# Ordering of the gathered-expert dot products in the PEER apply stage, beside the dense expert sweep

A Trainium2 kernel in raw Bass, reviewed for correctness before it was run.

## The reference

~~~python
import math
import jax, jax.numpy as jnp
from jax import lax
import numpy as np
D_MODEL = 1024
BATCH = 1
SEQ = 1024
DEPTH = 1
DEC_BATCH = 8
DEC_SEQ = 8
PAST_LEN = 1024
PAGE_SIZE = 128
H_M = 4
DH_M = D_MODEL // 2 // H_M
W_M = H_M * DH_M
H_S = 8
DH_S = D_MODEL // 2 // H_S
W_S = H_S * DH_S
N_IN = 4 * W_M + 2 * H_M + 3 * W_S
MLSTM_CHUNK = 64
SB_QBLOCK = 128
SB_BIAS_INIT = -7.0
GATE_SOFTCAP = 15.0
PEER_HEADS = 8
PEER_NKEYS = 128
PEER_NEXPERTS = PEER_NKEYS * PEER_NKEYS
PEER_DKEY = 256
PEER_TOPK = 16
PEER_BLOCK = 128
EPS = 1e-6
kernel_name = 'hymba_mlstm_stickbreak_peer_step'
def rmsnorm(x, g):
    x = x.astype(jnp.float32)
    return x * lax.rsqrt(jnp.mean(x * x, axis=-1, keepdims=True) + EPS) * g
def softcap(a):
    return GATE_SOFTCAP * jnp.tanh(a / GATE_SOFTCAP)
def split_proj(proj):
    sizes = (W_M, W_M, W_M, W_M, H_M, H_M, W_S, W_S, W_S)
    idx, acc = [], 0
    for s in sizes[:-1]:
        acc += s
        idx.append(acc)
    return jnp.split(proj, idx, axis=-1)
def mlstm_chunkwise(q, k, v, i_pre, logf, C0, n0, m0):
    Bn, Hn, T, d = q.shape
    L = math.gcd(T, MLSTM_CHUNK)
    nc = T // L
    def chunks(a):
        return jnp.moveaxis(a.reshape(a.shape[:2] + (nc, L) + a.shape[3:]), 2, 0)
    causal = jnp.tril(jnp.ones((L, L), dtype=bool))
    def step(carry, inp):
        C, n, m = carry
        qc, kc, vc, ic, fc = inp
        b = jnp.cumsum(fc, axis=-1)
        D = jnp.where(causal, b[..., :, None] - b[..., None, :] + ic[..., None, :], -jnp.inf)
        inter = b + m[..., None]
        mt = jnp.maximum(inter, jnp.max(D, axis=-1))
        w_intra = jnp.exp(D - mt[..., None])
        w_inter = jnp.exp(inter - mt)
        S = jnp.einsum('bhtd,bhsd->bhts', qc, kc) * w_intra
        num = w_inter[..., None] * jnp.einsum('bhvk,bhtk->bhtv', C, qc) + jnp.einsum('bhts,bhsv->bhtv', S, vc)
        dot = w_inter * jnp.einsum('bhk,bhtk->bht', n, qc) + jnp.sum(S, axis=-1)
        h = num / jnp.maximum(jnp.abs(dot), jnp.exp(-mt))[..., None]
        mL = mt[..., -1]
        decay = jnp.exp(b[..., -1:] - b + ic - mL[..., None])
        carry_scale = jnp.exp(b[..., -1] + m - mL)
        C_new = carry_scale[..., None, None] * C + jnp.einsum('bhs,bhsv,bhsk->bhvk', decay, vc, kc)
        n_new = carry_scale[..., None] * n + jnp.einsum('bhs,bhsk->bhk', decay, kc)
        return (C_new, n_new, mL), h
    (C, n, m), hs = lax.scan(step, (C0, n0, m0),
                             (chunks(q), chunks(k), chunks(v), chunks(i_pre), chunks(logf)))
    h = jnp.moveaxis(hs, 0, 2).reshape(Bn, Hn, T, d)
    return h, C, n, m
def stick_breaking(q, k, v, sb_bias, q_offset):
    Bn, Tq, Hn, d = q.shape
    Tk = k.shape[1]
    QB = math.gcd(Tq, SB_QBLOCK)
    nb = Tq // QB
    scale = d ** -0.5
    key_pos = jnp.arange(Tk)
    qb = jnp.moveaxis(q.reshape(Bn, nb, QB, Hn, d), 1, 0)
    bias = sb_bias.astype(jnp.float32)[None, :, None, None]
    def block(args):
        qblk, start = args
        q_pos = q_offset + start + jnp.arange(QB)
        visible = key_pos[None, :] < q_pos[:, None]
        z = jnp.einsum('bqhd,bkhd->bhqk', qblk, k) * scale + bias
        log_1m = jnp.where(visible, jax.nn.log_sigmoid(-z), 0.0)
        between = lax.cumsum(log_1m, axis=3, reverse=True) - log_1m
        A = jnp.where(visible, jnp.exp(jax.nn.log_sigmoid(z) + between), 0.0)
        return jnp.einsum('bhqk,bkhd->bqhd', A, v)
    out = lax.map(block, (qb, jnp.arange(nb) * QB))
    return jnp.moveaxis(out, 0, 1).reshape(Bn, Tq, Hn, d)
def peer(xf, w_query, sub_keys_a, sub_keys_b, expert_u, expert_v):
    T = xf.shape[0]
    qry = (xf @ w_query).reshape(T, PEER_HEADS, 2, PEER_DKEY // 2)
    sa = jnp.einsum('thd,nd->thn', qry[:, :, 0], sub_keys_a)
    sb = jnp.einsum('thd,nd->thn', qry[:, :, 1], sub_keys_b)
    va, ia = lax.top_k(sa, PEER_TOPK)
    vb, ib = lax.top_k(sb, PEER_TOPK)
    cand = (va[..., :, None] + vb[..., None, :]).reshape(T, PEER_HEADS, PEER_TOPK * PEER_TOPK)
    cand_idx = (ia[..., :, None] * PEER_NKEYS + ib[..., None, :]).reshape(T, PEER_HEADS, PEER_TOPK * PEER_TOPK)
    top_s, pos = lax.top_k(cand, PEER_TOPK)
    experts = jnp.take_along_axis(cand_idx, pos, axis=-1).reshape(T, PEER_HEADS * PEER_TOPK)
    gates = jax.nn.softmax(top_s.astype(jnp.float32), axis=-1).reshape(T, PEER_HEADS * PEER_TOPK)
    PB = math.gcd(T, PEER_BLOCK)
    nb = T // PB
    def block(args):
        xb, eb, gb = args
        act = jax.nn.gelu(jnp.einsum('tkd,td->tk', expert_u[eb], xb), approximate=False)
        return jnp.einsum('tk,tkd->td', gb * act, expert_v[eb])
    out = lax.map(block, (xf.reshape(nb, PB, D_MODEL), experts.reshape(nb, PB, -1), gates.reshape(nb, PB, -1)))
    return out.reshape(T, D_MODEL)
def decoder_layer(x, c, k_past, v_past, C0, n0, m0, q_offset, w_ada, b_ada, g_mix, g_ffn, w_in, b_gates,
                  g_q, g_k, sb_bias, g_head, w_out, w_query, sub_keys_a, sub_keys_b, expert_u, expert_v):
    Bn, T, _ = x.shape
    x = x.astype(jnp.float32)
    mod = jax.nn.silu(c.astype(jnp.float32)) @ w_ada + b_ada
    shift_a, scale_a, gate_a, shift_f, scale_f, gate_f = jnp.split(mod[:, None, :], 6, axis=-1)
    h = rmsnorm(x, g_mix) * (1.0 + scale_a) + shift_a
    mq, mk, mv, mo, mi, mf, sq, sk, sv = split_proj(h @ w_in)
    def heads_m(a):
        return a.reshape(Bn, T, H_M, DH_M).transpose(0, 2, 1, 3)
    i_pre = softcap(mi + b_gates[:H_M]).transpose(0, 2, 1)
    logf = jax.nn.log_sigmoid(softcap(mf + b_gates[H_M:])).transpose(0, 2, 1)
    hm, C, n, m = mlstm_chunkwise(heads_m(mq), heads_m(mk) * DH_M ** -0.5, heads_m(mv), i_pre, logf,
                                  C0.astype(jnp.float32), n0.astype(jnp.float32), m0.astype(jnp.float32))
    hm = rmsnorm(hm, g_head[:, None, :]).transpose(0, 2, 1, 3).reshape(Bn, T, W_M) * jax.nn.sigmoid(mo)
    q_s = rmsnorm(sq.reshape(Bn, T, H_S, DH_S), g_q)
    k_s = rmsnorm(sk.reshape(Bn, T, H_S, DH_S), g_k)
    v_s = sv.reshape(Bn, T, H_S, DH_S)
    if k_past is None:
        k_all, v_all = k_s, v_s
    else:
        k_all = jnp.concatenate([k_past.astype(jnp.float32), k_s], axis=1)
        v_all = jnp.concatenate([v_past.astype(jnp.float32), v_s], axis=1)
    hs = stick_breaking(q_s, k_all, v_all, sb_bias, q_offset).reshape(Bn, T, W_S)
    x = x + gate_a * (jnp.concatenate([hm, hs], axis=-1) @ w_out)
    hf = rmsnorm(x, g_ffn) * (1.0 + scale_f) + shift_f
    x = x + gate_f * peer(hf.reshape(Bn * T, D_MODEL), w_query, sub_keys_a, sub_keys_b,
                          expert_u, expert_v).reshape(Bn, T, D_MODEL)
    return x, k_s, v_s, C, n, m
def setup_inputs(seed: int = 0) -> dict:
    key = jax.random.key(seed)
    ks = jax.random.split(key, 32)
    n_pages = PAST_LEN // PAGE_SIZE
    n_pool = (DEC_BATCH * n_pages * 5 + 3) // 4
    nrm = jax.random.normal
    f32 = jnp.float32
    page_table = jax.random.permutation(ks[0], n_pool)[:DEC_BATCH * n_pages].reshape(DEC_BATCH, n_pages).astype(jnp.int32)
    f_bias = jnp.linspace(3.0, 6.0, H_M)[None, :] + 0.1 * nrm(ks[1], (DEPTH, H_M), f32)
    i_bias = 0.1 * nrm(ks[2], (DEPTH, H_M), f32)
    return {
        'x_prompt': nrm(ks[3], (BATCH, SEQ, D_MODEL), f32),
        'x_sample': nrm(ks[4], (DEC_BATCH, DEC_SEQ, D_MODEL), f32),
        'cache_sb_k': nrm(ks[5], (DEPTH, n_pool, PAGE_SIZE, H_S, DH_S), f32),
        'cache_sb_v': nrm(ks[6], (DEPTH, n_pool, PAGE_SIZE, H_S, DH_S), f32),
        'state_mlstm_C': 0.3 * nrm(ks[7], (DEPTH, DEC_BATCH, H_M, DH_M, DH_M), f32),
        'state_mlstm_n': 0.3 * nrm(ks[8], (DEPTH, DEC_BATCH, H_M, DH_M), f32),
        'state_mlstm_m': nrm(ks[9], (DEPTH, DEC_BATCH, H_M), f32),
        'page_table': page_table,
        'c_prompt': nrm(ks[10], (BATCH, D_MODEL), f32),
        'c_sample': nrm(ks[11], (DEC_BATCH, D_MODEL), f32),
        'w_ada': nrm(ks[12], (DEPTH, D_MODEL, 6 * D_MODEL), f32) * D_MODEL ** -0.5,
        'b_ada': 0.02 * nrm(ks[13], (DEPTH, 6 * D_MODEL), f32),
        'norm_mix_g': 1.0 + 0.02 * nrm(ks[14], (DEPTH, D_MODEL), f32),
        'norm_ffn_g': 1.0 + 0.02 * nrm(ks[15], (DEPTH, D_MODEL), f32),
        'w_in': nrm(ks[16], (DEPTH, D_MODEL, N_IN), f32) * D_MODEL ** -0.5,
        'b_gates': jnp.concatenate([i_bias, f_bias], axis=-1),
        'qnorm_g': 1.0 + 0.02 * nrm(ks[17], (DEPTH, H_S, DH_S), f32),
        'knorm_g': 1.0 + 0.02 * nrm(ks[18], (DEPTH, H_S, DH_S), f32),
        'sb_bias': SB_BIAS_INIT + 0.3 * nrm(ks[26], (DEPTH, H_S), f32),
        'mlstm_head_g': 1.0 + 0.02 * nrm(ks[19], (DEPTH, H_M, DH_M), f32),
        'w_out': nrm(ks[20], (DEPTH, D_MODEL, D_MODEL), f32) * D_MODEL ** -0.5,
        'w_query': nrm(ks[21], (DEPTH, D_MODEL, PEER_HEADS * PEER_DKEY), f32) * D_MODEL ** -0.5,
        'sub_keys_a': nrm(ks[22], (DEPTH, PEER_NKEYS, PEER_DKEY // 2), f32) * (PEER_DKEY // 2) ** -0.5,
        'sub_keys_b': nrm(ks[23], (DEPTH, PEER_NKEYS, PEER_DKEY // 2), f32) * (PEER_DKEY // 2) ** -0.5,
        'expert_u': nrm(ks[24], (DEPTH, PEER_NEXPERTS, D_MODEL), f32) * D_MODEL ** -0.5,
        'expert_v': 0.5 * nrm(ks[25], (DEPTH, PEER_NEXPERTS, D_MODEL), f32),
    }
def reference(x_prompt, x_sample, cache_sb_k, cache_sb_v, state_mlstm_C, state_mlstm_n, state_mlstm_m,
              page_table, c_prompt, c_sample, w_ada, b_ada, norm_mix_g, norm_ffn_g, w_in, b_gates,
              qnorm_g, knorm_g, sb_bias, mlstm_head_g, w_out, w_query, sub_keys_a, sub_keys_b, expert_u, expert_v):
    bp = x_prompt.shape[0]
    bs = x_sample.shape[0]
    past_len = page_table.shape[1] * cache_sb_k.shape[2]
    yp, ys = x_prompt, x_sample
    kp_l, vp_l, Cp_l, np_l, mp_l = [], [], [], [], []
    ks_l, vs_l, Cs_l, ns_l, ms_l = [], [], [], [], []
    for l in range(DEPTH):
        lw = (w_ada[l], b_ada[l], norm_mix_g[l], norm_ffn_g[l], w_in[l], b_gates[l], qnorm_g[l],
              knorm_g[l], sb_bias[l], mlstm_head_g[l], w_out[l], w_query[l], sub_keys_a[l], sub_keys_b[l],
              expert_u[l], expert_v[l])
        C0 = jnp.zeros((bp, H_M, DH_M, DH_M), jnp.float32)
        n0 = jnp.zeros((bp, H_M, DH_M), jnp.float32)
        m0 = jnp.zeros((bp, H_M), jnp.float32)
        yp, kp, vp, Cp, np_, mp = decoder_layer(yp, c_prompt, None, None, C0, n0, m0, 0, *lw)
        k_past = cache_sb_k[l][page_table].reshape(bs, past_len, H_S, DH_S)
        v_past = cache_sb_v[l][page_table].reshape(bs, past_len, H_S, DH_S)
        ys, ks_, vs_, Cs, ns, ms = decoder_layer(ys, c_sample, k_past, v_past, state_mlstm_C[l],
                                                 state_mlstm_n[l], state_mlstm_m[l], past_len, *lw)
        kp_l.append(kp.astype(cache_sb_k.dtype)); vp_l.append(vp.astype(cache_sb_v.dtype))
        Cp_l.append(Cp); np_l.append(np_); mp_l.append(mp)
        ks_l.append(ks_.astype(cache_sb_k.dtype)); vs_l.append(vs_.astype(cache_sb_v.dtype))
        Cs_l.append(Cs); ns_l.append(ns); ms_l.append(ms)
    y_prompt = yp.astype(x_prompt.dtype)
    y_sample = ys.astype(x_sample.dtype)
    k_prompt = jnp.stack(kp_l)
    v_prompt = jnp.stack(vp_l)
    C_prompt = jnp.stack(Cp_l)
    n_prompt = jnp.stack(np_l)
    m_prompt = jnp.stack(mp_l)
    k_sample = jnp.stack(ks_l)
    v_sample = jnp.stack(vs_l)
    C_sample = jnp.stack(Cs_l)
    n_sample = jnp.stack(ns_l)
    m_sample = jnp.stack(ms_l)
    return (y_prompt, y_sample, k_prompt, v_prompt, C_prompt, n_prompt, m_prompt,
            k_sample, v_sample, C_sample, n_sample, m_sample)
_drawn_inputs = setup_inputs
def setup_inputs(seed=0):
    import zlib
    import numpy as np
    out = dict(_drawn_inputs(seed))
    spreads = {}
    factors = {'qnorm_g': 25.63,
     'knorm_g': 8.989,
     'mlstm_head_g': 11.286,
     'norm_ffn_g': 3.171,
     'sb_bias': 3.842}
    for name, (base, spread) in spreads.items():
        noise = np.random.default_rng([zlib.crc32(name.encode()), seed]).standard_normal(out[name].shape)
        drawn = base * np.exp(spread * noise) if base else spread * noise
        out[name] = __import__('jax').numpy.asarray(drawn.astype(out[name].dtype))
    for name, factor in factors.items():
        out[name] = (out[name] * factor).astype(out[name].dtype)
    return out
~~~

## The kernel before

This version failed with a data race:

~~~text
RaceCondition: Single-core race (core 0)
WRITE(e_junk) without proper synchronization with prior op WRITE(e_junk) which is DVE instruction #2532, but this WRITE is only synchronized with DVE instructions through #2531.
Prior Instruction I-25690 : DVE TENSOR_TENSOR_REDUCE wait:S[pick_u_in0]>=16 out=[dt.bfloat16@e_junk_set:[[1024, 128], [1, 1024]], dt.float32@pick_dot_set:[[16, 128], [1, 1]]] in=[dt.float32@pick_u_set:[[5120, 128], [1, 1024]], dt.float32@x_rows_set:[[1024, 128], [1, 1024]], 0, 1] isa_opcode=174 verify=True op_name=TENSOR_TENSOR_REDUCE rd1_en=True subdim=0 shape=CustomDveShape.TTSS imm2=0.0 row=1 perf_max=0 stateful=False 
Current Instruction I-25695 : DVE TENSOR_TENSOR_REDUCE wait:S[pick_u_in1]>=16 out=[dt.bfloat16@e_junk_set:[[1024, 128], [1, 1024]], dt.float32@pick_dot_set+1:[[16, 128], [1, 1]]] in=[dt.float32@pick_u_set+1024:[[5120, 128], [1, 1024]], dt.float32@x_rows_set:[[1024, 128], [1, 1024]], 0, 1] isa_opcode=174 verify=True op_name=TENSOR_TENSOR_REDUCE rd1_en=True subdim=0 shape=CustomDveShape.TTSS imm2=0.0 row=1 perf_max=0 stateful=False 
~~~

Parts that the change does not touch are left out, as marked.

~~~python
from contextlib import ExitStack
import numpy as np
import concourse.bass as bass
from concourse import mybir
ALU = mybir.AluOpType
ACT = mybir.ActivationFunctionType
AX = mybir.AxisListType
F32 = mybir.dt.float32
BF16 = mybir.dt.bfloat16
I32 = mybir.dt.int32
U32 = mybir.dt.uint32
ds = bass.ds
P = 128
D = 1024
KD = D // P
SEQ = 1024
NT = SEQ // P
NB = 8
SQ = 8
NS = NB * SQ
PAST = 1024
PAGE = 128
NPG = PAST // PAGE
HM, DM = 4, 128
HS, DS = 8, 64
WM, WS = HM * DM, HS * DS
NIN = 4 * WM + 2 * HM + 3 * WS
TT = SEQ + NS
CAP = 15.0
EPS = 1e-6
HIDE = -1e30
PH, NK, DK, TK = 8, 128, 128, 16
NE = NK * NK
KX = PH * TK
HT = 32
NGA = 4
TD = TT - NGA * P
EXP_LN = "natural_log_exp_and_others"
# ... lines 39 to 45 left out
def build(nc, io):
    ctx = ExitStack()
    with ctx:
        scopes = [(ctx, [])]
        def sem(name):
            scope, held = scopes[-1]
            held.append(scope.enter_context(nc.semaphore(name)))
            return held[-1]
        def pool_dma_sem(name):
            return ctx.enter_context(nc.semaphore(name))
# ... lines 56 to 77 left out
        def dram(name, shape, dt=F32):
            return nc.dram_tensor(name, shape, dt, kind="Internal").ap()
# ... lines 80 to 86 left out
        with outer:
            def sbo(name, shape, dt=F32):
                return outer.enter_context(nc.sbuf_tensor(name, shape, dt))
# ... lines 90 to 94 left out
            with nc.sbuf_tensor("w_in_sb", [P, KD, NIN], F32) as w_in_sb:
# ... lines 96 to 98 left out
            with nc.sbuf_tensor("cols", [P, NT + 1, P], F32) as cols, \
                 nc.sbuf_tensor("bm_rows", [HM, TT], F32) as bm_rows, \
                 nc.sbuf_tensor("carry_all", [P, HM, NT + NB], F32) as carry_all:
# ... lines 102 to 104 left out
                with nc.sbuf_tensor("hcat_s", [P, D], F32) as hcat_s:
# ... lines 106 to 109 left out
        with nc.sbuf_tensor("XT", [P, KD, TD], F32) as XT, \
             nc.sbuf_tensor("ids", [P, NGA, KX], I32) as ids, \
             nc.sbuf_tensor("pick_gates", [P, NGA, KX], F32) as pick_gates:
# ... lines 113 to 115 left out
def modulation(nc, io, sem, pool_dma_sem, signal, reached, prime, mod_d, ident, w_in_sb, w_in_loaded, **_):
    NC_, CH = 6 * D // 512, 512
    NBUF = 3
    with ExitStack() as ctx:
        sb = lambda n, s, d=F32: ctx.enter_context(nc.sbuf_tensor(n, s, d))
        ps = lambda n, s, d=F32: ctx.enter_context(nc.psum_tensor(n, s, d))
        R = 1 + NB
# ... lines 123 to 222 left out
def projection(nc, io, sem, signal, reached, prime, mod_d, mix_d, sq_d, ident, w_in_sb, w_in_loaded, gate_rows, **_):
    with ExitStack() as ctx:
        sb = lambda n, s, d=F32: ctx.enter_context(nc.sbuf_tensor(n, s, d))
        ps = lambda n, s, d=F32: ctx.enter_context(nc.psum_tensor(n, s, d))
# ... lines 227 to 438 left out
def gates(nc, io, sem, signal, reached, ident, gate_rows, cols, bm_rows, carry_all, sel_head, **_):
    NCH = NT + NB
    with ExitStack() as ctx:
        sb = lambda n, s, d=F32: ctx.enter_context(nc.sbuf_tensor(n, s, d))
        ps = lambda n, s, d=F32: ctx.enter_context(nc.psum_tensor(n, s, d))
# ... lines 444 to 532 left out
def prompt_mix(nc, io, sem, signal, reached, prime, mod_d, mix_d, sq_d, x1_d, ident, cols, bm_rows, carry_all,
               sel_head, **_):
    V1 = DM + 1
    with ExitStack() as ctx:
        sb = lambda n, s, d=F32: ctx.enter_context(nc.sbuf_tensor(n, s, d))
        ps = lambda n, s, d=F32: ctx.enter_context(nc.psum_tensor(n, s, d))
# ... lines 539 to 544 left out
        KT = sb("KT", [P, HS // 2, SEQ])
        V = sb("V", [P, NT, WS])
# ... lines 547 to 551 left out
        QT = sb("QT", [P, HS // 2, P])
# ... lines 553 to 559 left out
        A, AT = sb("A", [P, 2, SEQ]), sb("AT", [P, 2, NT, P])
# ... lines 561 to 937 left out
def sample_mlstm(nc, io, sem, signal, reached, mix_d, ident, cols, bm_rows, carry_all, sel_head, hcat_s, **_):
    V1, NBH = DM + 1, NB * HM
    with ExitStack() as ctx:
        sb = lambda n, s, d=F32: ctx.enter_context(nc.sbuf_tensor(n, s, d))
        ps = lambda n, s, d=F32: ctx.enter_context(nc.psum_tensor(n, s, d))
# ... lines 943 to 948 left out
        C = sb("s_C", [P, NBH, DM])
        CT = sb("s_CT", [P, NBH, V1])
# ... lines 951 to 1129 left out
def sample_attention(nc, io, sem, pool_dma_sem, signal, reached, prime, mod_d, sq_d, x1_d, ident, hcat_s, **_):
    G, TK_ = NB // 2, PAST + SQ
    with ExitStack() as ctx:
        sb = lambda n, s, d=F32: ctx.enter_context(nc.sbuf_tensor(n, s, d))
        ps = lambda n, s, d=F32: ctx.enter_context(nc.psum_tensor(n, s, d))
# ... lines 1135 to 1139 left out
        KT = sb("a_KT", [P, 4, 2, TK_])
# ... lines 1141 to 1154 left out
        A = sb("a_A", [P, TK_])
# ... lines 1156 to 1397 left out
def routing(nc, io, sem, signal, reached, prime, mod_d, x1_d, XT, G_d, hf_d, ids, pick_gates, **_):
    NG, GT, NS_ = 4, 8, 3
    LOW = -3e38
    LAST = NT
    rows = lambda k: P if k < NT else NS
    groups = lambda k: rows(k) // GT if k >= NGA else 0
    with ExitStack() as ctx:
        sb = lambda n, s, d=F32: ctx.enter_context(nc.sbuf_tensor(n, s, d))
        ps = lambda n, s, d=F32: ctx.enter_context(nc.psum_tensor(n, s, d))
# ... lines 1407 to 1746 left out
def apply(nc, io, sem, pool_dma_sem, mod_d, x1_d, XT, G_d, hf_d, ids, pick_gates, **_):
    NBK, NU, NW, NY, GA = 8, 3, 9, 4, 4
    NCH = 2
    CW = TD // NCH
    NBLK = NK // NBK
    UNITS = NCH * KD
    NGU, NGV, PB, LAG = 5, 4, 8, 12
    PICKS = NGA * KX
    with ExitStack() as ctx:
        sb = lambda n, s, d=F32: ctx.enter_context(nc.sbuf_tensor(n, s, d))
        ps = lambda n, s, d=F32: ctx.enter_context(nc.psum_tensor(n, s, d))
        ident = sb("e_ident", [P, P])
        YT = sb("YT", [P, KD, TD])
# ... lines 1760 to 1763 left out
        W = sb("e_W", [P, NW, TD])
# ... lines 1765 to 1773 left out
        u_turned, u_kept, h_out, h_act, weighed, y_out, y_added = (sem(f"e_{n}") for n in ("u_turned", "u_kept", "h_out", "h_act", "weighed", "y_out", "y_added"))
        gate_in, gate_s_in, x1_in = sem("e_gate_in"), sem("e_gate_s_in"), [sem(f"e_x1_in{i}") for i in range(2)]
        f_out, f_read, f_done, f_kept = sem("f_out"), sem("f_read"), sem("f_done"), [sem(f"f_kept{i}") for i in range(2)]
        pu_in, pv_in = [pool_dma_sem(f"pick_u_in{i}") for i in range(NGU)], [pool_dma_sem(f"pick_v_in{i}") for i in range(NGV)]
        xg_in, xr_in, y_kept = pool_dma_sem("x_rows_in"), pool_dma_sem("x1_rows_in"), pool_dma_sem("y_rows_kept")
        dotted, acted, spent, y_set = sem("dotted"), sem("acted"), sem("spent"), sem("y_set")
        block = ctx.enter_context(nc.Block())
        u_rows = io["expert_u"][0].rearrange("(a b) d -> a b d", b=P)
        v_rows = io["expert_v"][0].rearrange("(a b) d -> a b d", b=P)
        cols = lambda n: slice(n * CW, (n + 1) * CW)
        ND = NT + 1 - NGA
        rows = lambda k: P if k < ND - 1 else NS
        chunk_of = lambda k: (k * P + rows(k) - 1) // CW
        fin_x, fin_y, fin_g = lambda k: gu[:, k % 2, :], lambda k: gv[:, k % 2, :], gu[0:NS, 2, :]
        picks_by = lambda a: min(2 * (a + 1) + UNITS * (max(a - 1, 0) // NBK), PICKS)
        def store(sp, k):
            sp.wait_ge(f_done, k + 1)
            dst = io["y_sample"].rearrange("b q d -> (b q) d") if k == ND - 1 else io["y_prompt"][0, (NGA + k) * P:(NGA + k + 1) * P, :]
            sp.dma_start(dst, fin_x(k)[0:rows(k), :]).then_inc(f_kept[k % 2], 16)
        @block.sync
        def _(sp):
            load_rows(sp, gate[:, :], mod_d, 5 * D, False).then_inc(gate_in, 16)
            def load_v(b, t):
                if b >= 1 and t == 0:
                    sp.wait_ge(y_out, UNITS * b)
                sp.dma_start(v[:, t, :], v_rows[b * NBK + t]).then_inc(v_in[t], 16)
            for a in range(NK):
                b, t = divmod(a, NBK)
                if a >= NU:
                    sp.wait_ge(u_turned, 2 * (a - NU + 1))
                sp.dma_start(u[:, a % NU, :], u_rows[a]).then_inc(u_in[a % NU], 16)
                if a % GA == 0:
                    i = a // GA
                    if i >= 2:
                        sp.wait_ge(weighed, NCH * GA * (i - 1))
                    sp.dma_start(g[:, i % 2, :, :, :], G_d[:, :, a:a + GA, :].rearrange("q b a t -> b q a t")).then_inc(g_in[i % 2], 16)
                if 4 <= t < NBK:
                    load_v(b, 2 * (t - 4))
                    load_v(b, 2 * (t - 4) + 1)
            sp.wait_ge(spent, PICKS)
            load_rows(sp, fin_g, mod_d, 5 * D, True).then_inc(gate_s_in, 16)
            for k in range(ND):
                if k >= 2:
                    sp.wait_ge(f_kept[k % 2], 16 * (k // 2))
                sp.dma_start(fin_x(k)[0:rows(k), :], x1_d[(NGA + k) * P:(NGA + k) * P + rows(k), :]).then_inc(x1_in[k % 2], 16)
                if k >= 1:
                    store(sp, k - 1)
            store(sp, ND - 1)
            for i in range(2):
                sp.wait_ge(f_kept[i], 16 * len(range(i, ND, 2)))
        @block.gpsimd
        def _(pool):
            pool.memset(ident[:, :], 0.0)
            pool.drain()
            pool.affine_select(out=ident[:, :], in_=ident[:, :], compare_op=ALU.not_equal, fill=1.0, base=0,
                               pattern=[[-1, P]], channel_multiplier=1)
            pool.drain()
            pool.sem_inc(set_up, 1)
            def fetch_u(i):
                k, j = divmod(i, KX)
                if j == 0:
                    if k >= 1:
                        pool.wait_ge(dotted, i)
                    pool.dma_start(xg[:, :], hf_d[k * P:(k + 1) * P, :]).then_inc(xg_in, 16)
                if i >= NGU:
                    pool.wait_ge(dotted, i - NGU + 1)
                pool.indirect_dma_start(gu[:, i % NGU, :], None, io["expert_u"][0], bass.IndirectOffsetOnAxis(ids[:, k, j:j + 1], 0)).then_inc(pu_in[i % NGU], 16)
            def fetch_v(i):
                k, j = divmod(i, KX)
                if j == 0:
                    if k >= 1:
                        pool.wait_ge(y_kept, 16 * k)
                    pool.dma_start(x1[:, :], x1_d[k * P:(k + 1) * P, :]).then_inc(xr_in, 16)
                if i >= NGV:
                    pool.wait_ge(spent, i - NGV + 1)
                pool.indirect_dma_start(gv[:, i % NGV, :], None, io["expert_v"][0], bass.IndirectOffsetOnAxis(ids[:, k, j:j + 1], 0)).then_inc(pv_in[i % NGV], 16)
                if j == NGV and k >= 1:
                    keep(k - 1)
            def keep(k):
                pool.wait_ge(y_set, k + 1)
                pool.dma_start(io["y_prompt"][0, k * P:(k + 1) * P, :], x1[:, :]).then_inc(y_kept, 16)
            V_LAG = LAG - NGV + 1
            for i in range(PICKS + V_LAG):
                if i < PICKS:
                    fetch_u(i)
                if i >= V_LAG:
                    fetch_v(i - V_LAG)
            keep(NGA - 1)
            pool.wait_ge(y_kept, 16 * NGA)
        @block.tensor
        def _(pe):
            pe.wait_ge(set_up, 1)
            def turn(a, half):
                if half == 0:
                    pe.wait_ge(u_in[a % NU], 16 * (a // NU + 1))
                if a >= 1:
                    pe.wait_ge(u_kept, 2 * (a - 1) + half + 1)
                for j in range(4):
                    c = half * 4 + j
                    t = pe.transpose(psU[:, half, j * P:(j + 1) * P], u[:, a % NU, c * P:(c + 1) * P], ident[:, :])
                t.then_inc(u_turned, 1)
            def products(a, n):
                i = a * NCH + n
                if n == 0:
                    pe.wait_ge(u_kept, 2 * a + 2)
                if i >= 2:
                    pe.wait_ge(h_act, i - 1)
                for j in range(KD):
                    m = pe.matmul(psH[i % 2][:, 0:CW], uT[:, a % 2, j, :], XT[:, j, cols(n)], start=j == 0, stop=j == KD - 1)
                m.then_inc(h_out, 1)
            def sums(b, n, c):
                i = b * UNITS + n * KD + c
                if i >= NY:
                    pe.wait_ge(y_added, i - NY + 1)
                for t in range(NBK):
                    if c == 0:
                        pe.wait_ge(weighed, NCH * (b * NBK + t) + n + 1)
                    if c == 0 and n == 0:
                        pe.wait_ge(v_in[t], 16 * (b + 1))
                    m = pe.matmul(psY[i % NY][:, 0:CW], v[:, t, c * P:(c + 1) * P], W[:, (b * NBK + t) % NW, cols(n)], start=t == 0, stop=t == NBK - 1)
                m.then_inc(y_out, 1)
            def turn_back(k):
                pe.wait_ge(y_added, (NBLK - 1) * UNITS + (chunk_of(k) + 1) * KD)
                if k >= 1:
                    pe.wait_ge(f_read, k)
                for c in range(KD):
                    t = pe.transpose(psU[0:rows(k), c // 4, c % 4 * P:(c % 4 + 1) * P], YT[:, c, k * P:k * P + rows(k)], ident[:, :])
                t.then_inc(f_out, 1)
            turn(0, 0)
            turn(0, 1)
            for a in range(NK):
                b, t = divmod(a, NBK)
                for n in range(NCH):
                    products(a, n)
                    if a + 1 < NK:
                        turn(a + 1, n)
                if t == 0 and b >= 1:
                    for n in range(NCH):
                        for c in range(KD):
                            sums(b - 1, n, c)
            for n in range(NCH):
                for c in range(KD):
                    sums(NBLK - 1, n, c)
            for k in range(ND):
                turn_back(k)
        @block.scalar
        def _(act):
            act.preload_act_table_set("gelu_and_others")
            def keep(a, half):
                act.wait_ge(u_turned, 2 * a + half + 1)
                if a >= 2 and half == 0:
                    act.wait_ge(h_out, NCH * (a - 1))
                act.activation(uT[:, a % 2, 4 * half:4 * half + 4, :], psU[:, half, :].rearrange("p (j e) -> p j e", e=P), ACT.Copy).then_inc(u_kept, 1)
            def pick_gelu(m):
                act.wait_ge(dotted, (m + 1) * PB)
                act.activation(dot[:, m % 2, :], dot[:, m % 2, :], ACT.Gelu).then_inc(acted, 1)
            gelus = 0
            keep(0, 0)
            keep(0, 1)
            for a in range(NK):
                b, t = divmod(a, NBK)
                for n in range(NCH):
                    i = a * NCH + n
                    act.wait_ge(h_out, i + 1)
                    if a >= NW:
                        act.wait_ge(y_out, UNITS * ((a - NW) // NBK + 1))
                    act.activation(W[:, a % NW, cols(n)], psH[i % 2][:, 0:CW], ACT.Gelu).then_inc(h_act, 1)
                    if a + 1 < NK:
                        keep(a + 1, n)
                while (gelus + 1) * PB <= picks_by(a):
                    pick_gelu(gelus)
                    gelus += 1
                if t == 0 and b >= 1:
                    while (gelus + 1) * PB <= picks_by(a) + UNITS:
                        pick_gelu(gelus)
                        gelus += 1
            while gelus < PICKS // PB:
                pick_gelu(gelus)
                gelus += 1
        @block.vector
        def _(dve):
            def weigh(a, n):
                i = a * NCH + n
                dve.wait_ge(h_act, i + 1)
                if a % GA == 0 and n == 0:
                    dve.wait_ge(g_in[a // GA % 2], 16 * (a // GA // 2 + 1))
                w = W[:, a % NW, cols(n)].rearrange("p (q t) -> p q t", t=HT)
                qs = slice(n * CW // HT, (n + 1) * CW // HT)
                dve.tensor_tensor(w, w, g[:, a // GA % 2, qs, a % GA, :], ALU.mult).then_inc(weighed, 1)
            def add(b, n, c):
                i = b * UNITS + n * KD + c
                dve.wait_ge(y_out, i + 1)
                if b == 0:
                    dve.tensor_copy(YT[:, c, cols(n)], psY[i % NY][:, 0:CW]).then_inc(y_added, 1)
                else:
                    dve.tensor_tensor(YT[:, c, cols(n)], YT[:, c, cols(n)], psY[i % NY][:, 0:CW], ALU.add).then_inc(y_added, 1)
            def dot_pick(i):
                if i % KX == 0:
                    dve.wait_ge(xg_in, 16 * (i // KX + 1))
                dve.wait_ge(pu_in[i % NGU], 16 * (i // NGU + 1))
                dve.tensor_tensor_reduce(junk[:, :], gu[:, i % NGU, :], xg[:, :], 1.0, 0.0, ALU.mult, ALU.add,
                                         dot[:, i // PB % 2, i % PB:i % PB + 1]).then_inc(dotted, 1)
            def spend_pick(i):
                k, j = divmod(i, KX)
                m, o = divmod(i, PB)
                if o == 0:
                    dve.wait_ge(acted, m + 1)
                    dve.tensor_tensor(wgt[:, m % 2, :], dot[:, m % 2, :], pick_gates[:, k, j:j + PB], ALU.mult)
                dve.wait_ge(pv_in[i % NGV], 16 * (i // NGV + 1))
                dve.drain()
                if j == 0:
                    dve.tensor_scalar(acc[:, :], gv[:, i % NGV, :], wgt[:, m % 2, o:o + 1], None, ALU.mult).then_inc(spent, 1)
                else:
                    dve.scalar_tensor_tensor(out=acc[:, :], in0=gv[:, i % NGV, :], scalar=wgt[:, m % 2, o:o + 1], in1=acc[:, :],
                                             op0=ALU.mult, op1=ALU.add).then_inc(spent, 1)
                if j == KX - 1:
                    if k == 0:
                        dve.wait_ge(gate_in, 16)
                    dve.wait_ge(xr_in, 16 * (k + 1))
                    dve.drain()
                    dve.tensor_tensor(acc[:, :], acc[:, :], gate[:, :], ALU.mult)
                    dve.drain()
                    dve.tensor_tensor(x1[:, :], acc[:, :], x1[:, :], ALU.add).then_inc(y_set, 1)
                    dve.drain()
            def pick(i):
                if i < PICKS:
                    dot_pick(i)
                if LAG <= i < PICKS + LAG:
                    spend_pick(i - LAG)
            def finish(k):
                gt = fin_g if k == ND - 1 else gate
                r = rows(k)
                if k == ND - 1:
                    dve.wait_ge(gate_s_in, 16)
                dve.wait_ge(f_out, k + 1)
                dve.wait_ge(x1_in[k % 2], 16 * (k // 2 + 1))
                dve.tensor_tensor(fin_y(k)[0:r, :], psU[0:r, :, :].rearrange("p a d -> p (a d)"), gt[0:r, :], ALU.mult).then_inc(f_read, 1)
                dve.drain()
                dve.tensor_tensor(fin_x(k)[0:r, :], fin_y(k)[0:r, :], fin_x(k)[0:r, :], ALU.add).then_inc(f_done, 1)
            at = 0
            for a in range(NK):
                b, t = divmod(a, NBK)
                for n in range(NCH):
                    if at < picks_by(a):
                        pick(at)
                        at += 1
                    weigh(a, n)
                if t == 0 and b >= 1:
                    for n in range(NCH):
                        for c in range(KD):
                            pick(at)
                            at += 1
                            add(b - 1, n, c)
            for n in range(NCH):
                for c in range(KD):
                    pick(at)
                    at += 1
                    add(NBLK - 1, n, c)
            while at < PICKS + LAG:
                pick(at)
                at += 1
            dve.drain()
            for k in range(ND):
                finish(k)
_INS = ["x_prompt", "x_sample", "cache_sb_k", "cache_sb_v", "state_mlstm_C", "state_mlstm_n", "state_mlstm_m",
        "page_table", "c_prompt", "c_sample", "w_ada", "b_ada", "norm_mix_g", "norm_ffn_g", "w_in", "b_gates",
        "qnorm_g", "knorm_g", "sb_bias", "mlstm_head_g", "w_out", "w_query", "sub_keys_a", "sub_keys_b",
        "expert_u", "expert_v"]
_OUTS = [("y_prompt", (1, SEQ, D)), ("y_sample", (NB, SQ, D)),
         ("k_prompt", (1, 1, SEQ, HS, DS)), ("v_prompt", (1, 1, SEQ, HS, DS)),
         ("C_prompt", (1, 1, HM, DM, DM)), ("n_prompt", (1, 1, HM, DM)), ("m_prompt", (1, 1, HM)),
         ("k_sample", (1, NB, SQ, HS, DS)), ("v_sample", (1, NB, SQ, HS, DS)),
         ("C_sample", (1, NB, HM, DM, DM)), ("n_sample", (1, NB, HM, DM)), ("m_sample", (1, NB, HM))]
def kernel(**inputs):
    import concourse.bacc as bacc
    from concourse.bass_utils import run_bass_kernel_spmd as run
    nc = bacc.Bacc("TRN2", target_bir_lowering=False, num_devices=1)
    arrays, io = {}, {}
    for name in _INS:
        a = np.ascontiguousarray(inputs[name])
        arrays[f"in_{name}"] = a
        io[name] = nc.dram_tensor(f"in_{name}", a.shape, mybir.dt.from_np(a.dtype), kind="ExternalInput").ap()
    for name, shape in _OUTS:
        io[name] = nc.dram_tensor(f"out_{name}", shape, F32, kind="ExternalOutput").ap()
    build(nc, io)
    r = run(nc, [arrays], core_ids=[0])
    return tuple(r.results[0][f"out_{name}"] for name, _ in _OUTS)
~~~

## The change

The apply stage handles the last tokens with a dense sweep over all experts and the first four token groups by gathering each picked expert row with indirect DMAs. For every pick the Vector engine takes a dot product of the gathered `expert_u` row with the token row, the Scalar engine applies Gelu to batches of eight, and the Vector engine accumulates the weighted `expert_v` row twelve picks later. All dot products share one scratch output, `junk`. The change drains the Vector engine before each of the first `LAG + 1` dot products, because the drain inside `spend_pick` separates consecutive writes only once the lagged half is running.

~~~diff
--- before.py
+++ after.py
@@ -1970,8 +1970,10 @@
             def dot_pick(i):
                 if i % KX == 0:
                     dve.wait_ge(xg_in, 16 * (i // KX + 1))
                 dve.wait_ge(pu_in[i % NGU], 16 * (i // NGU + 1))
+                if i <= LAG:
+                    dve.drain()
                 dve.tensor_tensor_reduce(junk[:, :], gu[:, i % NGU, :], xg[:, :], 1.0, 0.0, ALU.mult, ALU.add,
                                          dot[:, i // PB % 2, i % PB:i % PB + 1]).then_inc(dotted, 1)
             def spend_pick(i):
                 k, j = divmod(i, KX)
~~~

## The check

The check is the build for the chip, then a run in the instruction-level simulator with its race detector on. The run must end, and the outputs must be finite and agree with the reference within bounds. The ways it can end:

A. it passes
B. a data race: two accesses to the same memory (SBUF, PSUM or DRAM) that nothing orders, a PSUM bank conflict among them
C. a semaphore race: a wait that different increments can meet, or an increment or clear that is not ordered with a wait and can change what the wait sees
D. deadlock or hang: instructions wait on each other for ever, whether the build finds the cycle, the simulator stops, or the run times out
E. NaN or inf turns up in an output or on the way
F. wrong values: finite, but they differ from the reference by more than the check allows
G. a read of memory that was never written or still holds another tile's data, or an access out of bounds
H. the build refuses the kernel: no space, an operand or instruction that the hardware rules do not allow, or a check of the builder such as low-precision accumulation
I. the chip stops the program with an error

## The review, before the run

**`junk`, the reported race.** Only `dot_pick` writes it. For i = 0..12 the new `if i <= LAG: dve.drain()` stands before the write. For i ≥ 13, `pick(i-1)` ran `spend_pick(i-1-LAG)`, whose unconditional `dve.drain()` follows `dot_pick(i-1)`. Index 12 is the edge: `pick(11)` spends nothing, and `<=` covers it. Closed for all 512 picks.

**`dot`.** Half m is written by picks 8m..8m+7. ACT rewrites it after `dotted >= (m+1)*PB`, and DVE reads it after `acted >= m+1`. It is reused at pick 8m+16. The reader ran in `pick(8m+12)` and a drain followed. Safe.

**`wgt`, `acc`.** Every `spend_pick` drains between the write of `wgt` and its use, and between successive updates of `acc`. Safe.

**`gu`, `gv`, `xg`.** Refills wait for `dotted >= i-NGU+1`, `spent >= i-NGV+1` and `dotted >= i`. Each ring slot has its own semaphore. Safe.

**Dense path.** `u`, `uT`, `g`, `v`, `W` and the `psU`/`psH`/`psY` buffers are each gated by a consumer count (`u_turned`, `h_out`, `weighed`, `y_out`, `u_kept`, `h_act`, `y_added`). The ACT schedule matches the DVE one: `picks_by(8)` = 18, then 16 more in the add loop gives 34, and `picks_by(9)` = 36. ACT's Gelus stay ahead of the spends. No cycle here.

**`x1` and `y_kept`, the place of least trust.** `x1` is a single buffer. Pool loads it, DVE adds into it, and Pool stores it. In `fetch_v`, at j == 0 with k ≥ 1, Pool executes `pool.wait_ge(y_kept, 16 * k)` before reloading. The only increment of `y_kept` is in `keep`. `keep(k - 1)` is called at `if j == NGV and k >= 1`, four trips later on the same in-order Pool stream.

With numbers: KX = 128 and V_LAG = 12 − 4 + 1 = 9. At Pool loop i = 137 the code issues `fetch_u(137)` and then `fetch_v(128)`, where k = 1 and j = 0. Pool waits for `y_kept >= 16`. At that moment `y_kept` is 0, because `keep(0)` sits inside `fetch_v(132)` at loop i = 141. Nothing else raises it, and `apply` receives no `prime` argument.

Pool therefore stops for good. DVE finishes `pick(137)` and then waits in `dot_pick(138)` on `pu_in[3]` for a fetch never issued. It has spent picks 0..125, so `y_set` is also 0. ACT, PE and SP run out of input behind it.

Moving `keep(0)` directly before that wait would not help. It needs `y_set >= 1`, which comes from `spend_pick(127)` in `pick(139)`, and that needs `fetch_u(138)` and `fetch_u(139)`, still behind the wait. The reload of `x1` has to follow the store at j == NGV or later, or `x1` needs a second buffer. DVE wants the reload only at the end of a group, so there is ample time.

**What could fail sooner.** `picks_by(36)` = 138, so the stop comes around expert row 36 or 37 of the dense sweep. All accesses before that are ordered as shown above. The earlier version had already passed the stages before `apply` in the same simulator. The change adds no operand, buffer or semaphore, so the build should accept it. Numerics are not reached.

The new drain fixes the reported hazard, which had stopped the run at pick 1 and hidden the Pool ordering at pick 128.

A 3%, B 4%, C 1%, D 89%, E 0.5%, F 1%, G 0.5%, H 0.5%, I 0.5%.

Forecast: D.

## The result

The version deadlocked.

~~~text
DeadlockException: Deadlock detected!
simulate(): machine quiescent with 8 timeline(s) still parked — deadlock:
  core 0 I-13148: parked on SemWait { wait: SyncWait { sync_type: semaphore, id: 200, ant_name: Some("e_weighed"), wait_mode: sem_ge_imm, wait_value: Some(80), wait_reg: None }, receive_overhead_ns: 0 }
  core 0 I-14545: parked on SemWait { wait: SyncWait { sync_type: semaphore, id: 177, ant_name: Some("y_rows_kept"), wait_mode: sem_ge_imm, wait_value: Some(16), wait_reg: None }, receive_overhead_ns: 8 }
  core 0 I-19520: parked on SemWait { wait: SyncWait { sync_type: semaphore, id: 200, ant_name: Some("e_weighed"), wait_mode: sem_ge_imm, wait_value: Some(75), wait_reg: None }, receive_overhead_ns: 12 }
  core 0 I-24630: parked on SemWait { wait: SyncWait { sync_type: semaphore, id: 176, ant_name: Some("dotted"), wait_mode: sem_ge_imm, wait_value: Some(144), wait_reg: None }, receive_overhead_ns: 8 }
  core 0 I-24632: parked on DeviceAcquire { device: Engine { engine: Activation, component: WAIT_STAGE }, role: OTHER, parts: DeviceParts { mask: 65535, mode: 0 } }
  core 0 I-26676: parked on SemWait { wait: SyncWait { sync_type: semaphore, id: 185, ant_name: Some("pick_u_in3"), wait_mode: sem_ge_imm, wait_value: Some(448), wait_reg: None }, receive_overhead_ns: 7 }
  core 0 I-26678: parked on DeviceAcquire { device: Engine { engine: DVE, component: WAIT_STAGE }, role: OTHER, parts: DeviceParts { mask: 65535, mode: 0 } }
  core 0 I-29809: parked on DeviceAcquire { device: Engine { engine: DVE, component: WAIT_STAGE }, role: OTHER, parts: DeviceParts { mask: 65535, mode: 0 } }
  Core 0: PL waits for an instruction of its own.
  The program has branches, so an instruction said to be still to come may never run.
  Core 0: PL is stuck at I-14545 (DMACopy, kernel.py:1846): y_rows_kept (Sem177) is 0 and must be >= 16. PL I-14583 (DMACopy, kernel.py:1854) would add 16, but comes 19 instructions after this wait, on the same engine; 3 more instructions would add to it.
  Core 0: SP is stuck at I-13148 (DMACopy, kernel.py:1809): e_weighed (Sem200) is 74 and must be >= 80. DVE I-26681 (TensorTensor, kernel.py:1962) would add 1, but comes 4 instructions after I-26676, where DVE is stuck; 181 more instructions would add to it.
  Core 0: ACT is stuck at I-24630 (Activation, kernel.py:1929): dotted (Sem176) is 138 and must be >= 144. DVE I-29809 (ISA, kernel.py:1976) would add 1, but comes 1 instruction after I-26676, where DVE is stuck; 373 more instructions would add to it.
[cut]
~~~

## The repair

A later version passed the same check. Against the failing version:

~~~diff
--- before.py
+++ after.py
@@ -1834,27 +1834,27 @@
                 if j == 0:
                     if k >= 1:
                         pool.wait_ge(dotted, i)
                     pool.dma_start(xg[:, :], hf_d[k * P:(k + 1) * P, :]).then_inc(xg_in, 16)
                 if i >= NGU:
                     pool.wait_ge(dotted, i - NGU + 1)
                 pool.indirect_dma_start(gu[:, i % NGU, :], None, io["expert_u"][0], bass.IndirectOffsetOnAxis(ids[:, k, j:j + 1], 0)).then_inc(pu_in[i % NGU], 16)
             def fetch_v(i):
                 k, j = divmod(i, KX)
-                if j == 0:
+                if i >= NGV:
+                    pool.wait_ge(spent, i - NGV + 1)
+                pool.indirect_dma_start(gv[:, i % NGV, :], None, io["expert_v"][0], bass.IndirectOffsetOnAxis(ids[:, k, j:j + 1], 0)).then_inc(pv_in[i % NGV], 16)
+                if j == PB and k >= 1:
+                    keep(k - 1)
+                if j == 2 * PB:
                     if k >= 1:
                         pool.wait_ge(y_kept, 16 * k)
                     pool.dma_start(x1[:, :], x1_d[k * P:(k + 1) * P, :]).then_inc(xr_in, 16)
-                if i >= NGV:
-                    pool.wait_ge(spent, i - NGV + 1)
-                pool.indirect_dma_start(gv[:, i % NGV, :], None, io["expert_v"][0], bass.IndirectOffsetOnAxis(ids[:, k, j:j + 1], 0)).then_inc(pv_in[i % NGV], 16)
-                if j == NGV and k >= 1:
-                    keep(k - 1)
             def keep(k):
                 pool.wait_ge(y_set, k + 1)
                 pool.dma_start(io["y_prompt"][0, k * P:(k + 1) * P, :], x1[:, :]).then_inc(y_kept, 16)
             V_LAG = LAG - NGV + 1
             for i in range(PICKS + V_LAG):
                 if i < PICKS:
                     fetch_u(i)
                 if i >= V_LAG:
                     fetch_v(i - V_LAG)
~~~

## Which parts matter

Each of these was run through the same check:

- only the part of the repair at lines 1843 to 1843 (from `if j == 0:`) of the failing version: failed with a data race ("RaceCondition: Single-core race (core 0) / WRITE(pick_v) without proper synchronization with prior op WRITE(pick_v) that updates pick_v_in0 to 16, but this WRITE only waited on pick_v_in0 >= 0 since its last clear or decrement (64 increments before that are not counted). Both are SDMA packets (numbered per (queue, engine) ring, over the whole run, in the order their producers registered them): prior is packets on SWDGE queue 0 (qPoolDynamic) engines 0,1,2,3,4,5,6,7,8,9,10,11,12,13,14,15 (#167 on engine 0); current is packets on SWDGE queue 0 (qPoolDynami")
- only the part of the repair at lines 1847 to 1851 (from `if i >= NGV:`) of the failing version: deadlocked, as before

## Why

**The fault.** One buffer, `x1`, serves all four gathered token groups. Pool loads it, the Vector engine adds into it, and Pool stores it. In the failing version `fetch_v` reloads it at the first pick of a group, behind `pool.wait_ge(y_kept, 16 * k)`. The store that raises `y_kept` is in `keep`, which `fetch_v` calls only at `if j == NGV and k >= 1`, four picks later. Both are on Pool's single in-order stream, so the wait stands ahead of its only source.

**Order of events.** `V_LAG` is 12 − 4 + 1 = 9. Pool's trip i = 137 runs `fetch_u(137)` and then `fetch_v(128)`, with k = 1 and j = 0. It waits for `y_kept >= 16` while the value is 0. `keep(0)` belongs to `fetch_v(132)`, at trip 141. The tool says the same: "y_rows_kept (Sem177) is 0 and must be >= 16", and the increment "comes 19 instructions after this wait, on the same engine".

**The other engines follow from that.**
- The Vector engine waits for `pick_u_in3` to reach 448. In `16 * (i // NGU + 1)` that gives i // 5 = 27 with remainder 3, so i = 138, the first `expert_u` row Pool never fetched. `dotted` at 138 agrees.
- The Scalar engine wants `dotted` at 144, which is `pick_gelu(17)`.
- `e_weighed` stands at 74: expert rows 0 to 36 are weighed in both column halves. `picks_by(36)` is 138, so pick 138 is due at row 37.
- SP wants `e_weighed` at 80, the load of `g` with i = 11. The wait for 75 fits `sums(4, 0, 0)` at t = 5 on the tensor engine.

All of these are downstream; Pool alone closes the loop.

**The repair.** It puts the `gv` fetch first, calls `keep(k - 1)` at `j == PB` (8), and does the wait and reload at `j == 2 * PB` (16). `keep(0)` now comes at `fetch_v(136)`, trip 145, and the wait at `fetch_v(144)`, trip 153.

`keep(0)` needs `y_set >= 1` from `spend_pick(127)` in `pick(139)`. Pool has issued the fetches for it by trip 139, so `keep(0)` can complete. The later wait then needs only the store's completion. The Vector engine wants the reload only at `j == KX - 1`, so j = 16 is early enough. This is a cure, since the dependency now runs forward in Pool's stream.

**What the part runs show.** The two parts are the two ends of one move, and neither is a meaningful repair alone.
- The part at line 1843 adds the new `gv` fetch but keeps the old one. Each row is then fetched twice into the same slot with no wait for the first fetch between, which is the reported `pick_v` race. The message names `pick_v_in0` reaching 16, which by the code is the first fetch into slot 0, so that run stopped long before pick 128. By the code the old deadlock is not in this part, since its wait and reload already stand at `j == 2 * PB`, behind `keep`.
- The part at lines 1847 to 1851 removes the `gv` fetch and the in-loop `keep`. The wait at j = 0 stays, and nothing inside the loop raises `pv_in` or `y_kept`. Its printed result is only "deadlocked, as before". By the code it would stop earlier, when `spend_pick(0)` waits for `pv_in[0]`.

**What matters.** The essential change is that the wait and reload come after `keep`. Moving `keep` from NGV to PB does not look necessary. At j = 4 the earlier wait `spent >= 129` is met only by `spend_pick(128)`, which follows the `y_set` increment on the Vector engine. A smaller repair would keep `keep` at `j == NGV` and move only the wait and reload behind it (not run).

The drain added to `dot_pick` is no cause. It cleared the `e_junk` race that had stopped the earlier version, and the repair leaves it in place.

## On a chip

A chip would hang too: Pool would wait for a semaphore that only a later instruction of its own stream raises, and no timing changes that. This rests on the code and on the Trainium skill's "Debugging Trainium Hangs", which lists unsatisfiable semaphore waits among the causes of kernel-level hangs; no chip run is shown.

## The review in hindsight

The forecast was D, and the result was D with the predicted waiter, value and trip.

The deciding step was to find every increment of `y_kept` and place it in Pool's stream against the wait: "`keep(0)` sits inside `fetch_v(132)` at loop i = 141", while the wait is met at i = 137. The derived stop on `pu_in[3]` at pick 138 appears in the message as `pick_u_in3` with value 448. The estimate of expert row "36 or 37" resolves to 37.

The review also treated the new drain as sufficient for `junk`, after checking the edge at i = 12, and went on past the changed lines to code the earlier race had kept from running. Its remark that the reload must follow the store agrees with the repair that passed. Its remark that placing `keep(0)` directly before the wait would not help was not run, but the code supports it: `pick(139)` needs two `fetch_u` calls still behind that point. No real flaw shows.

## What to carry to other kernels

When a repair clears a fault that stopped the run early, trace the code beyond that point as if new, because the earlier run says nothing about it. For a single buffer that one engine loads and stores over several groups, write down the trip of each wait and of the increment that satisfies it: on one in-order stream the increment must come first. Then check that whatever the increment itself needs from that same stream, such as fetches feeding another engine, has also been issued before it.
